# A change to a kernel

A Trainium2 kernel in Tile. Each change is traced through the code before it is run; then its result is given, and at the end why.

## The inputs

From the reference program:

~~~python
D_MODEL = 1024
BATCH = 1
SEQ = 512
DEPTH = 2
CHUNK = 64
Q_BLOCK = 128
PLE_DIM = 256
D_FF = 2816
EPS = 1e-6
SSD_HEADS = 16
SSD_HEAD_DIM = 64
D_SSM = SSD_HEADS * SSD_HEAD_DIM
SSD_GROUPS = 2
SSD_HEADS_PER_GROUP = SSD_HEADS // SSD_GROUPS
SSD_STATE = 128
CONV_WIDTH = 4
CONV_DIM = D_SSM + 2 * SSD_GROUPS * SSD_STATE
MLA_HEADS = 8
QK_NOPE_DIM = 128
QK_ROPE_DIM = 64
V_HEAD_DIM = 128
Q_LORA_RANK = 384
KV_LORA_RANK = 256
D_MLA = MLA_HEADS * V_HEAD_DIM
D_MIX = D_SSM + D_MLA
ROPE_THETA = 10000.0
IN_WIDTHS = (D_SSM, CONV_DIM, SSD_HEADS, Q_LORA_RANK, KV_LORA_RANK, QK_ROPE_DIM)
D_IN_PROJ = D_SSM + CONV_DIM + SSD_HEADS + Q_LORA_RANK + KV_LORA_RANK + QK_ROPE_DIM
kernel_name = "hybrid_ssd_mla_macaron_ple"
~~~

The reference program's inputs, by name, type and shape:

~~~text
x: float32 [1, 512, 1024]
p: float32 [2, 1, 512, 256]
positions: int32 [1, 512]
ffn1_norm: float32 [2, 1024]
ffn1_w_in: float32 [2, 1024, 5632]
ffn1_w_out: float32 [2, 2816, 1024]
mix_norm: float32 [2, 1024]
w_in_mix: float32 [2, 1024, 3280]
conv_w: float32 [2, 4, 1536]
conv_b: float32 [2, 1536]
dt_bias: float32 [2, 16]
a_log: float32 [2, 16]
d_skip: float32 [2, 16]
ssd_norm: float32 [2, 1024]
q_a_norm: float32 [2, 384]
w_q_b: float32 [2, 384, 1536]
kv_a_norm: float32 [2, 256]
w_kv_b: float32 [2, 256, 2048]
w_out_mix: float32 [2, 2048, 1024]
ffn2_norm: float32 [2, 1024]
ffn2_w_in: float32 [2, 1024, 5632]
ffn2_w_out: float32 [2, 2816, 1024]
ple_norm: float32 [2, 1024]
w_ple_gate: float32 [2, 1024, 1024]
w_ple_proj: float32 [2, 256, 1024]
final_norm: float32 [1024]
~~~

## The kernel

This version passes the check below. Parts that the changes do not touch are left out, as marked.

~~~python
from collections import deque
from contextlib import ExitStack
import concourse.bass as bass
import concourse.tile as tile
from concourse import mybir
from concourse._compat import with_exitstack
from concourse.masks import make_identity
F32 = mybir.dt.float32
F32R = mybir.dt.float32r
BF16 = mybir.dt.bfloat16
I32 = mybir.dt.int32
AF = mybir.ActivationFunctionType
ALU = mybir.AluOpType
AX = mybir.AxisListType
P = 128
T = 512
NC4 = T // P
D = 1024
KD = D // P
FF = 2816
KF = FF // P
EPS = 1e-6
HS = 16
DSSM = 1024
CONV = 1536
QL = 384
KVL = 256
HM = 8
O_XBC = 1024
O_DT = O_XBC + CONV
O_QA = O_DT + HS
O_KV = O_QA + QL
O_KR = O_KV + KVL
SCALE = 192.0 ** -0.5
NEG = -1e30
NSLOT = 76
NRAW = 3
NW = 3
LOOK_DMA = 5
LOOK_SPLIT = 2
TWO_PI = 6.283185307179586
# ... lines 42 to 44 left out
class _Buf:
    __slots__ = ("ap", "tag", "pool")
    def __init__(self, ap, tag, pool):
        self.ap, self.tag, self.pool = ap, tag, pool
    def __getitem__(self, k):
        return self.ap[k]
    @property
    def f(self):
        return self.ap if self.ap.dtype == F32 else self.ap.bitcast(F32)
class _Slots:
    def __init__(self, pool, n, prefix):
        self.pool, self.free, self.n, self.low = pool, deque(f"{prefix}{i}" for i in range(n)), 0, n
    def get(self, dt=F32, shape=(P, T)):
        assert self.free, "no buffer is free"
        tag = self.free.popleft()
        self.low = min(self.low, len(self.free))
        self.n += 1
        return _Buf(self.pool.tile(list(shape), dt, tag=tag, name=f"{tag}_{self.n}"), tag, self)
    def put(self, *bufs):
        for b in bufs:
            self.free.append(b.tag)
@with_exitstack
def kernel_body(ctx: ExitStack, tc: tile.TileContext, a: dict, out: bass.AP):
    nc = tc.nc
    L = a["ffn1_norm"].shape[0]
    const = ctx.enter_context(tc.tile_pool(name="const", bufs=1))
    slots = _Slots(ctx.enter_context(tc.tile_pool(name="slots", bufs=1)), NSLOT, "s")
    banks = _Slots(
        ctx.enter_context(tc.tile_pool(name="banks", bufs=1, space=bass.MemoryType.PSUM)), 8, "b"
    )
    p_raw = ctx.enter_context(tc.tile_pool(name="p_raw", bufs=NRAW))
    p_hi = ctx.enter_context(tc.tile_pool(name="p_hi", bufs=NW))
    p_lo = ctx.enter_context(tc.tile_pool(name="p_lo", bufs=NW))
    small = ctx.enter_context(tc.tile_pool(name="small", bufs=2))
    def S(dt=F32, shape=(P, T)):
        return slots.get(dt, shape)
    def B(shape=(P, T)):
        return banks.get(F32, shape)
    uid = [0]
    def sm(tag, shape, dt=F32, bufs=None):
        uid[0] += 1
        return small.tile(list(shape), dt, tag=tag, name=f"{tag}_{uid[0]}", bufs=bufs)
    mm = nc.tensor.matmul
    tr = nc.tensor.transpose
    V = nc.vector
    A = nc.scalar
    G = nc.gpsimd
    units = []
    def unit(key, nk, cols, *loads):
        units.append((key, nk, cols, loads))
    def kview(w, k0, nk, c0, n):
        return w[k0 * P:(k0 + nk) * P, c0:c0 + n].rearrange("(k p) f -> p k f", p=P)
    def plan_ffn(i, nm, w_in, w_out):
        for f in range(KF):
            unit((i, nm, "g", f), KD, P, (None, kview(w_in, 0, KD, f * P, P)))
            unit((i, nm, "u", f), KD, P, (None, kview(w_in, 0, KD, FF + f * P, P)))
        for m in range(KD):
            for k0 in range(0, KF, 8):
                nk = min(8, KF - k0)
                unit((i, nm, "o", m, k0), nk, P, (None, kview(w_out, k0, nk, m * P, P)))
    def plan_in(i, key, c0):
        unit((i, key), KD, P, (None, kview(a["w_in_mix"][i], 0, KD, c0, P)))
    def plan_z(i, g):
        for k0 in range(0, KD, 2):
            unit((i, "z", g, k0), 2, 512, (None, kview(a["w_in_mix"][i], k0, 2, g * 512, 512)))
    def plan_qk(i, h):
        unit((i, "qn", h), 3, P, (None, kview(a["w_q_b"][i], 0, 3, h * 192, P)))
        unit((i, "kn", h), 2, P, (None, kview(a["w_kv_b"][i], 0, 2, h * 256, P)))
    def plan_rv(i, q):
        wq = a["w_q_b"][i].rearrange("(k p) (h e) -> p k h e", p=P, e=192)
        unit((i, "qr", q), 3, 256,
             *[((k, h), wq[:, k, 4 * q + h, 128:192]) for k in range(3) for h in range(4)])
        wk = a["w_kv_b"][i].rearrange("(k p) (h e) -> p k h e", p=P, e=256)
        unit((i, "v", q), 2, 512,
             *[((k, None), wk[:, k, 4 * q:4 * q + 4, 128:256]) for k in range(2)])
    def plan_so(i, m):
        unit((i, "so", m), 8, P, (None, kview(a["w_out_mix"][i], 0, 8, m * P, P)))
    def plan_mo(i, q, m2):
        unit((i, "mo", q, m2), 4, 256, (None, kview(a["w_out_mix"][i], 8 + 4 * q, 4, m2 * 256, 256)))
    def plan_layer(i):
        plan_ffn(i, "f1", a["ffn1_w_in"][i], a["ffn1_w_out"][i])
        w = a["w_in_mix"][i]
        unit((i, "dr"), KD, 80,
             (slice(0, 16), kview(w, 0, KD, O_DT, HS)), (slice(16, 80), kview(w, 0, KD, O_KR, 64)))
        for j in (8, 9, 10, 11):
            plan_in(i, ("x", j), O_XBC + j * P)
        for j in range(4):
            plan_in(i, ("x", j), O_XBC + j * P)
        plan_z(i, 0)
        for j in range(4, 8):
            plan_in(i, ("x", j), O_XBC + j * P)
        plan_z(i, 1)
        for j in range(3):
            plan_in(i, ("q", j), O_QA + j * P)
        for j in range(2):
            plan_in(i, ("kv", j), O_KV + j * P)
        plan_rv(i, 0)
        plan_qk(i, 0)
        plan_qk(i, 1)
        for m in range(8):
            plan_so(i, m)
            if m == 1:
                plan_qk(i, 2)
            if m == 3:
                plan_qk(i, 3)
        plan_rv(i, 1)
        plan_qk(i, 4)
        plan_qk(i, 5)
        for m2 in range(4):
            plan_mo(i, 0, m2)
            if m2 == 0:
                plan_qk(i, 6)
                plan_qk(i, 7)
        for m2 in range(4):
            plan_mo(i, 1, m2)
        plan_ffn(i, "f2", a["ffn2_w_in"][i], a["ffn2_w_out"][i])
        for m in range(KD):
            unit((i, "pg", m), KD, P, (None, kview(a["w_ple_gate"][i], 0, KD, m * P, P)))
            unit((i, "pp", m), 2, P, (None, kview(a["w_ple_proj"][i], 0, 2, m * P, P)))
    for i in range(L):
        plan_layer(i)
    loaded, split = [], []
    def load_one():
        key, nk, cols, loads = units[len(loaded)]
        raw = p_raw.tile([P, 1024], F32, tag="raw", name=f"raw{len(loaded)}")
        v = raw[:, :nk * cols].rearrange("p (k f) -> p k f", k=nk)
        for where, src in loads:
            if where is None:
                dst = v
            elif isinstance(where, slice):
                dst = v[:, :, where]
            else:
                k, h = where
                if h is None:
                    dst = v[:, k].rearrange("p (h e) -> p h e", h=4)
                else:
                    dst = v[:, k, h * 64:(h + 1) * 64]
            nc.sync.dma_start(out=dst, in_=src)
        loaded.append((raw, nk, cols))
    def split_one():
        j = len(split)
        while len(loaded) <= j:
            load_one()
        raw, nk, cols = loaded[j]
        n = nk * cols
        hi = p_hi.tile([P, 1024], F32R, tag="hi", name=f"hi{j}")
        lo = p_lo.tile([P, 1024], F32R, tag="lo", name=f"lo{j}")
        A.copy(hi[:, :n], raw[:, :n])
        V.tensor_tensor(lo[:, :n], raw[:, :n], hi[:, :n].bitcast(F32), op=ALU.subtract)
        loaded[j] = None
        split.append((hi[:, :n].rearrange("p (k f) -> p k f", k=nk),
                      lo[:, :n].rearrange("p (k f) -> p k f", k=nk)))
    taken = [0]
    def weights(key):
        j = taken[0]
        assert units[j][0] == key, (units[j][0], key)
        taken[0] += 1
        while len(loaded) < min(j + 1 + LOOK_DMA, len(units)):
            load_one()
        while len(split) < min(j + 1 + LOOK_SPLIT, len(units)):
            split_one()
        got, split[j] = split[j], None
        return got
    ident = const.tile([P, P], F32, name="ident")
    make_identity(nc, ident)
    ones = const.tile([P, P], F32, name="ones")
    V.memset(ones, 1.0)
    half = const.tile([P, 16], F32, name="half")
    V.memset(half, -0.5)
    x0 = []
    for q in range(4):
        s0, s1 = S(), S()
        for hf, s in enumerate((s0, s1)):
            nc.sync.dma_start(
                out=s.ap.rearrange("p (c f) -> p c f", c=NC4),
                in_=a["x"][0, :, (2 * q + hf) * P:(2 * q + hf + 1) * P].rearrange("(c p) f -> p c f", p=P))
        x0 += [s0, s1]
    vecs = []
    VR = {"ffn1_norm": 0, "mix_norm": 8, "ffn2_norm": 16, "ple_norm": 24, "conv_b": 32, "conv_w": 44,
          "q_a_norm": 92, "kv_a_norm": 95, "final": 97}
    for i in range(L):
        vr = const.tile([P, P], F32, name=f"vr{i}")
        if i == 0:
            V.memset(vr, 0.0)
        else:
            G.memset(vr, 0.0)
        for nm, n in (("ffn1_norm", 8), ("mix_norm", 8), ("ffn2_norm", 8), ("ple_norm", 8), ("conv_b", 12),
                      ("q_a_norm", 3), ("kv_a_norm", 2)):
            A.dma_start(out=vr[VR[nm]:VR[nm] + n, :], in_=a[nm][i].rearrange("(k p) -> k p", p=P))
        A.dma_start(out=vr[44:92, :], in_=a["conv_w"][i].rearrange("w (j p) -> (w j) p", p=P))
        A.dma_start(out=vr[97:105, :], in_=a["final_norm"].rearrange("(k p) -> k p", p=P))
        vecs.append(vr)
    hb = []
    for i in range(L):
        row = {}
        for nm in ("dt_bias", "a_log", "d_skip"):
            t = const.tile([P, HS], F32, name=f"{nm}{i}")
            A.dma_start(out=t, in_=a[nm][i:i + 1, :].to_broadcast([P, HS]))
            row[nm] = t
        hb.append(row)
    inv = const.tile([P, 32], F32, name="inv")
    A.dma_start(out=inv, in_=a["rope_inv"][0:1, :].to_broadcast([P, 32]))
    pos_i = const.tile([4, P], I32, name="pos_i")
    A.dma_start(out=pos_i, in_=a["positions"].rearrange("b (c p) -> (b c) p", p=P))
    tri = const.tile([P, P], F32, name="tri")
    stri = const.tile([P, P], F32, name="stri")
    G.affine_select(out=tri, in_=ones, compare_op=ALU.is_ge, fill=0.0, base=0, pattern=[[1, P]],
                    channel_multiplier=-1)
    G.affine_select(out=stri, in_=ones, compare_op=ALU.is_gt, fill=0.0, base=0, pattern=[[-1, P]],
                    channel_multiplier=1)
    stri_r = const.tile([P, P], F32R, name="stri_r")
    V.tensor_copy(stri_r, stri)
    mk_l = const.tile([P, P], BF16, name="mk_l")
    mk_r = const.tile([P, P], BF16, name="mk_r")
    G.memset(mk_l, 0.0)
    G.memset(mk_r, 0.0)
    G.memset(mk_l[0:1, 0:64], 1.0)
    G.memset(mk_r[0:1, 64:128], NEG)
    vec = []
    for i in range(L):
        t = const.tile([P, P], F32, name=f"vec{i}")
        vec.append(t)
    def make_vec(i):
        b = B()
        tr(b[:, :P], vecs[i], ident)
        A.copy(vec[i], b[:, :P])
        banks.put(b)
    def vcol(i, nm, k):
        c = VR[nm] + k
        return vec[i][:, c:c + 1]
    def acc_wx(b, w, X, k0=0, first=True, last=True, cs=slice(None)):
        hi, lo = w
        nk = hi.shape[1]
        for kk in range(nk):
            xh, xl = X[k0 + kk]
            st, en = first and kk == 0, last and kk == nk - 1
            mm(b, lhsT=hi[:, kk, cs], rhs=xh, start=st, stop=False)
            mm(b, lhsT=hi[:, kk, cs], rhs=xl, start=False, stop=False)
            mm(b, lhsT=lo[:, kk, cs], rhs=xh, start=False, stop=en)
    def acc_xw(b, w, kk, xp, c, first, last):
        hi, lo = w
        xh, xl = xp
        cs = slice(c * P, (c + 1) * P)
        mm(b, lhsT=xh[:, cs], rhs=hi[:, kk], start=first, stop=False)
        mm(b, lhsT=xl[:, cs], rhs=hi[:, kk], start=False, stop=False)
        mm(b, lhsT=xh[:, cs], rhs=lo[:, kk], start=False, stop=last)
    def halves(src, hi, lo):
        A.copy(hi, src)
        V.tensor_tensor(lo, src, hi.bitcast(F32), op=ALU.subtract)
    class Norm:
        def __init__(self, n, gain=None, dim=D):
            self.n, self.gain, self.dim, self.k, self.X, self.acc = n, gain, dim, 0, [], None
        def add(self, src, operand=True):
            k = self.k
            self.k += 1
            if operand:
                hi, lo = S(F32R), S(F32R)
                w = self.gain(k)
                A.activation(hi.ap, src, AF.Copy, scale=w)
                V.scalar_tensor_tensor(out=lo.ap, in0=src, scalar=w, in1=hi.f, op0=ALU.mult, op1=ALU.subtract)
                self.X.append((hi, lo))
            else:
                y = S()
                A.activation(y.ap, src, AF.Copy, scale=self.gain(k))
                self.X.append(y)
            if self.acc is None:
                self.acc = S()
                A.activation(self.acc.ap, src, AF.Square)
            else:
                sq = S()
                A.activation(sq.ap, src, AF.Square)
                V.tensor_tensor(self.acc.ap, self.acc.ap, sq.ap, op=ALU.add)
                slots.put(sq)
        @property
        def ops(self):
            return [(h.ap, l.ap) for h, l in self.X]
        def stats(self, prior=None):
            b = B()
            bv = b.ap.rearrange("p (c e) -> p c e", c=8)
            for c in range(NC4):
                mm(bv[:, c, :], lhsT=self.acc[:, c * P:(c + 1) * P], rhs=ones[:, :64], start=True, stop=True)
            slots.put(self.acc)
            v = sm("nv", [P, NC4], bufs=4)
            if prior is None:
                V.tensor_scalar(v, bv[:, 0:NC4, 0], 1.0 / self.dim, EPS, op0=ALU.mult, op1=ALU.add)
            else:
                r2 = sm("nr2", [P, NC4], bufs=4)
                V.tensor_tensor(r2, prior, prior, op=ALU.mult)
                V.tensor_tensor(v, bv[:, 0:NC4, 0], r2, op=ALU.mult)
                V.tensor_scalar(v, v, 1.0 / self.dim, EPS, op0=ALU.mult, op1=ALU.add)
            banks.put(b)
            r = sm("nr", [P, NC4], bufs=6)
            G.tensor_tensor(r, v, half[:, :NC4], op=ALU.pow)
            if prior is not None:
                r3 = sm("nr", [P, NC4], bufs=6)
                V.tensor_tensor(r3, r, prior, op=ALU.mult)
                r = r3
            self.r = r
        def spread(self):
            b = B()
            for c in range(NC4):
                tr(b[:, c * P:(c + 1) * P], self.r[:, c:c + 1].to_broadcast([P, P]), ident)
            self.rb = S()
            A.copy(self.rb.ap, b.ap)
            banks.put(b)
        def drop(self):
            for h, l in self.X:
                slots.put(h, l)
            if self.rb is not None:
                slots.put(self.rb)
        rb = None
    def gain(i, nm):
        return lambda k: vcol(i, nm, k)
    h = []
    def ffn(i, nm, norm, nxt):
        hid = []
        def evac(bg, bu):
            g, u = S(), S()
            V.tensor_tensor(g.ap, bg.ap, norm.rb.ap, op=ALU.mult)
            banks.put(bg)
            A.activation(g.ap, g.ap, AF.Silu)
            V.tensor_tensor(u.ap, bu.ap, norm.rb.ap, op=ALU.mult)
            banks.put(bu)
            V.tensor_tensor(g.ap, g.ap, u.ap, op=ALU.mult)
            slots.put(u)
            hi, lo = S(F32R), S(F32R)
            halves(g.ap, hi.ap, lo.ap)
            slots.put(g)
            hid.append((hi, lo))
        X = norm.ops
        held = []
        for f in range(KF):
            bg, bu = B(), B()
            acc_wx(bg.ap, weights((i, nm, "g", f)), X)
            if f == 1:
                norm.spread()
            acc_wx(bu.ap, weights((i, nm, "u", f)), X)
            if f == 0:
                norm.stats()
            held.append((bg, bu))
            if f >= 1:
                for pair in held:
                    evac(*pair)
                held = []
        norm.drop()
        H = [(p.ap, q.ap) for p, q in hid]
        for m in range(KD):
            b = B()
            for k0 in range(0, KF, 8):
                acc_wx(b.ap, weights((i, nm, "o", m, k0)), H, k0, k0 == 0, k0 + 8 >= KF)
            V.scalar_tensor_tensor(out=h[m].ap, in0=b.ap, scalar=0.5, in1=h[m].ap, op0=ALU.mult, op1=ALU.add)
            banks.put(b)
            nxt.add(h[m].ap)
        for p, q in hid:
            slots.put(p, q)
    cos2 = const.tile([P, NC4, 2, 32], F32, name="cos2")
    sin2 = const.tile([P, NC4, 2, 32], F32, name="sin2")
    def rope_tables():
        pf = sm("pf", [4, P], bufs=1)
        V.tensor_copy(pf, pos_i)
        b = B()
        tr(b[:, 0:4], pf, ident[0:4, 0:4])
        post = sm("post", [P, 4], bufs=1)
        V.tensor_copy(post, b[:, 0:4])
        banks.put(b)
        s = S()
        ang, n, r, w = (s[:, k * 128:(k + 1) * 128] for k in range(4))
        for c in range(NC4):
            V.tensor_scalar(ang[:, c * 32:(c + 1) * 32], inv, post[:, c:c + 1], None, op0=ALU.mult)
        big = 12582912.0
        V.tensor_scalar(n, ang, 1.0 / TWO_PI, big, op0=ALU.mult, op1=ALU.add)
        V.tensor_scalar(n, n, big, None, op0=ALU.subtract)
        V.scalar_tensor_tensor(out=r, in0=n, scalar=-C1, in1=ang, op0=ALU.mult, op1=ALU.add)
        V.scalar_tensor_tensor(out=r, in0=n, scalar=-C2, in1=r, op0=ALU.mult, op1=ALU.add)
        V.scalar_tensor_tensor(out=r, in0=n, scalar=-C3, in1=r, op0=ALU.mult, op1=ALU.add)
        V.tensor_scalar(r, r, 3.1415925, -3.1415925, op0=ALU.min, op1=ALU.max)
        rv = r.rearrange("p (c e) -> p c e", c=NC4)
        A.activation(sin2[:, :, 0, :], rv, AF.Sin)
        A.activation(w, r, AF.Sin, scale=0.5)
        V.tensor_scalar(sin2[:, :, 1, :], sin2[:, :, 0, :], -1.0, None, op0=ALU.mult)
        V.tensor_tensor(w, w, w, op=ALU.mult)
        wv = w.rearrange("p (c e) -> p c e", c=NC4)
        V.tensor_scalar(cos2[:, :, 0, :], wv, -2.0, 1.0, op0=ALU.mult, op1=ALU.add)
        V.tensor_copy(cos2[:, :, 1, :], cos2[:, :, 0, :])
        slots.put(s)
    def rotate(src, cosv, sinv, n):
        t1, t2 = S(), S()
        v1 = t1[:, :n * 64].rearrange("p (n e) -> p n e", n=n)
        v2 = t2[:, :n * 64].rearrange("p (n e) -> p n e", n=n)
        V.tensor_tensor(v1, src, cosv, op=ALU.mult)
        V.tensor_tensor(v2, src, sinv, op=ALU.mult)
        G.tensor_tensor(v1[:, :, 0:32], v1[:, :, 0:32], v2[:, :, 32:64], op=ALU.add)
        G.tensor_tensor(v1[:, :, 32:64], v1[:, :, 32:64], v2[:, :, 0:32], op=ALU.add)
        slots.put(t2)
        return t1, v1
    def merge(dense, sparse, every):
        due = every
        for dt in dense:
            due -= dt
            while sparse is not None and due <= 0:
                due += every
                if next(sparse, None) is None:
                    sparse = None
        if sparse is not None:
            for _ in sparse:
                pass
    def mixer(i, norm, nxt):
        X = norm.ops
# ... lines 453 to 456 left out
        def in_group(key):
            b = B()
            acc_wx(b.ap, weights((i, key)), X)
            return b
# ... lines 461 to 466 left out
        def conv_a(j, b):
            x, y = S(), S()
            V.tensor_tensor(x.ap, b.ap, norm.rb.ap, op=ALU.mult)
            banks.put(b)
            wc = lambda t: vcol(i, "conv_w", t * 12 + j)
            A.activation(y.ap, x.ap, AF.Identity, bias=vcol(i, "conv_b", j), scale=wc(3))
            for s in (1, 2, 3):
                V.scalar_tensor_tensor(out=y[:, s:], in0=x[:, :T - s], scalar=wc(3 - s), in1=y[:, s:],
                                       op0=ALU.mult, op1=ALU.add)
            slots.put(x)
            A.activation(y.ap, y.ap, AF.Silu)
            return y
# ... lines 479 to 491 left out
        def over_c(t):
            return t[:, None, :].to_broadcast([P, NC4, HS])
        s16 = [P, NC4, HS]
        z0 = sm("d_z", s16)
        V.tensor_tensor(z0, dv[:, :, 0:16], over_c(hrow["dt_bias"]), op=ALU.add)
        mx = sm("d_m", s16)
        V.tensor_scalar(mx, z0, 0.0, None, op0=ALU.max)
        V.scalar_tensor_tensor(out=z0, in0=z0, scalar=0.0, in1=mx, op0=ALU.min, op1=ALU.subtract)
        e = sm("d_e", s16)
        A.activation(e, z0, AF.Exp)
        eA = sm("d_a", [P, HS])
        A.activation(eA, hrow["a_log"], AF.Exp)
        u = sm("d_u", s16)
        V.tensor_scalar(u, e, 1.0, None, op0=ALU.add)
        ln = sm("d_l", s16)
        A.activation(ln, u, AF.Ln)
        V.scalar_tensor_tensor(out=e, in0=u, scalar=1.0, in1=e, op0=ALU.subtract, op1=ALU.subtract)
        V.reciprocal(u, u)
        V.tensor_tensor(e, e, u, op=ALU.mult)
        V.tensor_tensor(ln, ln, e, op=ALU.subtract)
        dt = sm("d_dt", s16)
        V.tensor_tensor(dt, ln, mx, op=ALU.add)
        dA = sm("d_dA", s16)
        V.tensor_scalar(eA, eA, -1.0, None, op0=ALU.mult)
        V.tensor_tensor(dA, dt, over_c(eA), op=ALU.mult)
        dAh, dAl = sm("d_dAh", s16, F32R), sm("d_dAl", s16, F32R)
        halves(dA, dAh, dAl)
# ... lines 519 to 523 left out
        b = B()
        for k, tm in enumerate((tri, stri, ones)):
            mm(b[:, k * 64:(k + 1) * 64], lhsT=tm, rhs=dA.rearrange("p c e -> p (c e)"), start=True, stop=True)
        b10 = in_group(("x", 10))
        dec = sm("d_dec", [P, 3, NC4, HS])
        A.activation(dec.rearrange("p k c e -> p (k c e)"), b[:, 0:192], AF.Exp)
        banks.put(b)
        ea, dte, cd = dec[:, 0], dec[:, 1], dec[:, 2]
        Ct[0] = conv_a(10, b10)
        b11 = in_group(("x", 11))
        Ct[1] = conv_a(11, b11)
        def c_rows(t):
            return t.rearrange("p c j e -> p c (j e)")
        kt, kv_ = rotate(dv[:, :, 16:80], c_rows(cos2), c_rows(sin2), NC4)
        slots.put(drt)
        kd = [S(F32R), S(F32R)]
        kdv = [t.ap.rearrange("p (c j e) -> p c j e", c=NC4, j=2) for t in kd]
        for j in range(2):
            A.copy(kdv[0][:, :, j], kv_)
            V.tensor_tensor(kdv[1][:, :, j], kv_, kdv[0][:, :, j].bitcast(F32), op=ALU.subtract)
        slots.put(kt)
        def key_rows():
            st["kr"] = []
            for t in kd:
                b = B()
                for c in range(NC4):
                    tr(b[:, c * P:(c + 1) * P], t.f[:, c * P:(c + 1) * P], ident)
                r = S(F32R)
                A.copy(r.ap, b.ap)
                banks.put(b)
                slots.put(t)
                st["kr"].append(r)
        def x_tile(j):
            b = in_group(("x", j))
            return conv_a(j, b)
        zs = [[None] * NC4, [None] * NC4]
        def z_dense(g):
            bz = [B() for _ in range(NC4)]
            for k0 in range(0, KD, 2):
                w = weights((i, "z", g, k0))
                for kk in range(2):
                    for c in range(NC4):
                        acc_xw(bz[c].ap, w, kk, X[k0 + kk], c, k0 + kk == 0, k0 + kk == KD - 1)
                    yield 2.6
            for c in range(NC4):
                zs[g][c] = S()
                A.activation(zs[g][c].ap, bz[c].ap, AF.Silu, scale=norm.r[:, c:c + 1])
                banks.put(bz[c])
        def hv(t):
            return t.rearrange("p (e d) -> p e d", d=64)
        def hb8(t, c, g):
            return t[:, c, g * 8:(g + 1) * 8, None].to_broadcast([P, 8, 64])
        yT = []
        def ssd(g, xc):
            b = B()
            for c in range(NC4):
                tr(b[:, c * P:(c + 1) * P], Bt[g][:, c * P:(c + 1) * P], ident)
            Bk = S()
            A.copy(Bk.ap, b.ap)
            banks.put(b)
            yield 1
            b = B()
            for c in range(NC4):
                cs = slice(c * P, (c + 1) * P)
                mm(b[:, cs], lhsT=Bt[g][:, cs], rhs=Ct[g][:, cs], start=True, stop=True)
            cb = S()
            cbv = cb.ap.rearrange("p (c e) -> p c e", c=NC4)
            V.tensor_tensor(cbv, b.ap.rearrange("p (c e) -> p c e", c=NC4),
                            tri[:, None, :].to_broadcast([P, NC4, P]), op=ALU.mult)
            banks.put(b)
            slots.put(Bt[g])
            yield 1
            xdt, xsd, xde = [], [], []
            for c in range(NC4):
                b = B()
                for j in range(4):
                    tr(b[:, j * P:(j + 1) * P], xc[j][:, c * P:(c + 1) * P], ident)
                t, d = S(), S()
                V.tensor_tensor(hv(t.ap), hv(b.ap), hb8(dt, c, g), op=ALU.mult)
                V.tensor_tensor(hv(d.ap), hv(b.ap),
                                hrow["d_skip"][:, g * 8:(g + 1) * 8, None].to_broadcast([P, 8, 64]), op=ALU.mult)
# ... lines 605 to 613 left out
            def seg_rows(c, q):
                sh, sl = S(F32R), S(F32R)
                hs = slice(g * 8 + q * 4, g * 8 + q * 4 + 4)
                tb = tri[:, None, :].to_broadcast([P, 4, P])
                for eng, s, d in ((V, sh, dAh), (G, sl, dAl)):
                    eng.tensor_tensor(s.ap.rearrange("p (e l) -> p e l", e=4), tb,
                                      d.bitcast(F32)[:, c, hs, None].to_broadcast([P, 4, P]), op=ALU.mult)
                return sh, sl
            def seg(c, rows):
                sh, sl = rows
                b = B()
                mm(b.ap, lhsT=stri_r, rhs=sh.ap, start=True, stop=False)
                mm(b.ap, lhsT=stri_r, rhs=sl.ap, start=False, stop=True)
                slots.put(sh, sl)
                M = S()
                A.activation(M.ap, b.ap, AF.Exp)
                banks.put(b)
                mv = M.ap.rearrange("p (e l) -> p e l", e=4)
                V.tensor_tensor(mv, mv, cbv[:, c, None, :].to_broadcast([P, 4, P]), op=ALU.mult)
                return M
# ... lines 634 to 659 left out
            def scaled(c, r):
                t = xsd[c]
                V.scalar_tensor_tensor(out=t.ap, in0=t.ap, scalar=r, in1=wn[g].ap, op0=ALU.mult, op1=ALU.mult)
            late = None
            for n, (c, q) in enumerate(todo):
# ... lines 665 to 690 left out
                for hh in range(8):
                    M = Ms[c, hh // 4]
# ... lines 693 to 713 left out
        for _ in z_dense(0):
# ... lines 715 to 717 left out
        def dense_b():
            for j in range(4, 8):
                b = B()
                w = weights((i, ("x", j)))
                for k in range(KD):
                    acc_wx(b.ap, (w[0][:, k:k + 1], w[1][:, k:k + 1]), X, k, k == 0, k == KD - 1)
                    if k % 2:
                        yield 1.3
                xc1.append(conv_a(j, b))
            yield from z_dense(1)
# ... lines 728 to 730 left out
        def dense_c():
            for nm, nn, cnt in (("q", qn, 3), ("kv", kn, 2)):
                for j in range(cnt):
                    b = B()
                    w = weights((i, (nm, j)))
                    for k in range(KD):
                        acc_wx(b.ap, (w[0][:, k:k + 1], w[1][:, k:k + 1]), X, k, k == 0, k == KD - 1)
                        if k % 2:
                            yield 1.3
                    nn.add(b.ap)
                    banks.put(b)
                if nm == "kv":
                    qn.stats(norm.r)
            sq = sm("sq", [P, NC4])
            V.tensor_scalar(sq, qn.r, SCALE, None, op0=ALU.mult)
# ... lines 746 to 748 left out
        merge(dense_c(), ssd(1, xc1), 1.0)
        kn.stats(norm.r)
        norm.drop()
        Q, Kv = qn.ops, kn.ops
        qh, kh, qrow, vv = {}, {}, {}, {}
        def dense_rv(q):
            w = weights((i, "qr", q))
            q2 = []
            for c in range(NC4):
                b = B()
                for k in range(3):
                    acc_xw(b[:, :256], w, k, Q[k], c, k == 0, k == 2)
                rc = cos2[:, c].rearrange("p j e -> p (j e)")[:, None, :].to_broadcast([P, 4, 64])
                rs = sin2[:, c].rearrange("p j e -> p (j e)")[:, None, :].to_broadcast([P, 4, 64])
                t, tv = rotate(b[:, :256].rearrange("p (n e) -> p n e", n=4), rc, rs, 4)
                banks.put(b)
                s = S(F32R)
                sv = s.ap.rearrange("p (n j e) -> p n j e", n=4, j=2)
                A.copy(sv[:, :, 0], tv)
                V.tensor_tensor(sv[:, :, 1], tv, sv[:, :, 0].bitcast(F32), op=ALU.subtract)
                slots.put(t)
                q2.append(s)
                yield 1.0
            if kn.rb is None:
                kn.spread()
            w = weights((i, "v", q))
            for c in range(NC4):
                b = B()
                for k in range(2):
                    acc_xw(b.ap, w, k, Kv[k], c, k == 0, k == 1)
                hi, lo = S(F32R), S(F32R)
                r = kn.r[:, c:c + 1]
                A.activation(hi.ap, b.ap, AF.Copy, scale=r)
                V.scalar_tensor_tensor(out=lo.ap, in0=b.ap, scalar=r, in1=hi.f, op0=ALU.mult, op1=ALU.subtract)
                banks.put(b)
                vv[q, c] = (hi, lo)
                yield 1.3
            for n in range(4):
                b = B()
                for c in range(NC4):
                    tr(b[:, c * P:(c + 1) * P], q2[c].f[:, n * P:(n + 1) * P], ident)
                s = S(F32R)
                A.copy(s.ap, b.ap)
                banks.put(b)
                qrow[4 * q + n] = s
            slots.put(*q2)
            yield 0.9
        def dense_qk(hd):
            b = B()
            acc_wx(b.ap, weights((i, "qn", hd)), Q)
            hi, lo = S(F32R), S(F32R)
            halves(b.ap, hi.ap, lo.ap)
            banks.put(b)
            qh[hd] = (hi, lo)
            yield 1.9
            b = B()
            acc_wx(b.ap, weights((i, "kn", hd)), Kv)
            t = S()
            V.tensor_tensor(t.ap, b.ap, kn.rb.ap, op=ALU.mult)
            banks.put(b)
            hi, lo = S(F32R), S(F32R)
# ... lines 810 to 813 left out
        def scores(hd, qb):
# ... lines 815 to 818 left out
            kr = st["kr"]
            mm(b[:, :n], lhsT=ql[0][:, qs], rhs=kl[0][:, :n], start=True, stop=False)
            mm(b[:, :n], lhsT=ql[0][:, qs], rhs=kl[1][:, :n], start=False, stop=False)
            mm(b[:, :n], lhsT=ql[1][:, qs], rhs=kl[0][:, :n], start=False, stop=False)
            mm(b[:, :n], lhsT=qrow[hd][:, qs], rhs=kr[0][:, :n], start=False, stop=False)
            mm(b[:, :n], lhsT=qrow[hd][:, qs], rhs=kr[1][:, :n], start=False, stop=False)
            mm(b[:, n - P:n], lhsT=mk_l, rhs=mk_r, start=False, stop=True)
            m = sm("a_m", [P, 1], bufs=4)
            V.tensor_reduce(out=m, in_=b[:, :n], axis=AX.X, op=ALU.max)
# ... lines 828 to 835 left out
            V.tensor_scalar(pr[:, :n], pr[:, :n], ri, None, op0=ALU.mult)
            return pr
        place = {0: (0, 0), 1: (1, 0), 2: (2, 0), 3: (1, 384)}
        order = {0: (0,), 1: (0, 1), 2: (0, 2, 1), 3: (0, 2, 1, 3)}
# ... lines 840 to 879 left out
            def behind():
                hd, qb, pr = pend.popleft()
                if qb == 0:
                    pts[hd] = [[S(F32R) for _ in range(3)] for _ in range(2)]
                flip(hd, qb, pr, pts[hd])
                if qb == NC4 - 1:
                    done.append(hd)
            def value():
                hd = done.popleft()
                values(hd, pts.pop(hd))
# ... lines 890 to 906 left out
        def add_h(m, b):
            V.tensor_tensor(h[m].ap, b.ap, h[m].ap, op=ALU.add)
            banks.put(b)
        def dense_so():
            Y = [(p.ap, q.ap) for p, q in yT]
# ... lines 912 to 925 left out
        def dense_mo(q, last):
            O = [tuple(t.ap for t in mo[4 * q + n]) for n in range(4)]
# ... lines 928 to 941 left out
        def run(gen):
            for _ in gen:
                pass
# ... lines 945 to 951 left out
        merge(dense_mo(0, False), attend(range(4, 8)), 1.3)
        qn.drop()
        kn.drop()
        slots.put(*st["kr"])
        run(dense_mo(1, True))
    def ple_load(i):
        ps = [S(), S()]
        for k in range(2):
            nc.sync.dma_start(out=ps[k].ap.rearrange("p (c f) -> p c f", c=NC4),
                              in_=a["p"][i, 0, :, k * P:(k + 1) * P].rearrange("(c p) f -> p c f", p=P))
        return ps
    def ple(i, norm, nxt, ps, last):
        pT = []
        for k in range(2):
            b = B()
            for c in range(NC4):
                tr(b[:, c * P:(c + 1) * P], ps[k][:, c * P:(c + 1) * P], ident)
            hi, lo = S(F32R), S(F32R)
            halves(b.ap, hi.ap, lo.ap)
            banks.put(b)
            slots.put(ps[k])
            pT.append((hi, lo))
        X = norm.ops
        Y = [(p.ap, q.ap) for p, q in pT]
        def evac(m, bg, bp):
            g = S()
            V.tensor_tensor(g.ap, bg.ap, norm.rb.ap, op=ALU.mult)
            banks.put(bg)
            A.activation(g.ap, g.ap, AF.Sigmoid)
            V.tensor_tensor(g.ap, bp.ap, g.ap, op=ALU.mult)
            banks.put(bp)
            V.tensor_tensor(h[m].ap, h[m].ap, g.ap, op=ALU.add)
            slots.put(g)
            nxt.add(h[m].ap, operand=not last)
        held = []
        for m in range(KD):
            bg, bp = B(), B()
            acc_wx(bg.ap, weights((i, "pg", m)), X)
            if m == 0:
                norm.stats()
            acc_wx(bp.ap, weights((i, "pp", m)), Y)
            held.append((m, bg, bp))
            if m == 1:
                norm.spread()
            if m >= 1:
                for t in held:
                    evac(*t)
                held = []
        norm.drop()
        for p, q in pT:
            slots.put(p, q)
    if True:
        make_vec(0)
        n1 = Norm(KD, gain(0, "ffn1_norm"))
        for m in range(KD):
            b = B()
            for c in range(NC4):
                tr(b[:, c * P:(c + 1) * P], x0[m][:, c * P:(c + 1) * P], ident)
            t = S()
            V.tensor_copy(t.ap, b.ap)
            banks.put(b)
            slots.put(x0[m])
            h.append(t)
            n1.add(t.ap)
        for i in range(1, L):
            make_vec(i)
        rope_tables()
        nxt = n1
        for i in range(L):
            nm = Norm(KD, gain(i, "mix_norm"))
            ffn(i, "f1", nxt, nm)
            n2 = Norm(KD, gain(i, "ffn2_norm"))
            mixer(i, nm, n2)
            n3 = Norm(KD, gain(i, "ple_norm"))
            ps = ple_load(i)
            ffn(i, "f2", n2, n3)
            last = i == L - 1
            nxt = Norm(KD, gain(i, "final") if last else gain(i + 1, "ffn1_norm"))
            ple(i, n3, nxt, ps, last)
        nxt.stats()
        for c in range(NC4):
            for hf in range(2):
                b = B()
                for j in range(4):
                    tr(b[:, j * P:(j + 1) * P], nxt.X[hf * 4 + j][:, c * P:(c + 1) * P], ident)
                o = S()
                if hf:
                    V.tensor_scalar(o.ap, b.ap, nxt.r[:, c:c + 1], None, op0=ALU.mult)
                else:
                    A.activation(o.ap, b.ap, AF.Copy, scale=nxt.r[:, c:c + 1])
                banks.put(b)
                nc.sync.dma_start(out=out[0, c * P:(c + 1) * P, hf * 512:(hf + 1) * 512], in_=o.ap)
                slots.put(o)
    assert taken[0] == len(units)
_INS = ['x', 'p', 'positions', 'ffn1_norm', 'ffn1_w_in', 'ffn1_w_out', 'mix_norm', 'w_in_mix', 'conv_w', 'conv_b',
        'dt_bias', 'a_log', 'd_skip', 'ssd_norm', 'q_a_norm', 'w_q_b', 'kv_a_norm', 'w_kv_b', 'w_out_mix',
        'ffn2_norm', 'ffn2_w_in', 'ffn2_w_out', 'ple_norm', 'w_ple_gate', 'w_ple_proj', 'final_norm']
def kernel(**inputs):
    import numpy as _np
    import concourse.bacc as _bacc
    import concourse.tile as _tile
    from concourse import mybir as _mybir
    from concourse.bass_utils import run_bass_kernel_spmd as _run
    nc = _bacc.Bacc("TRN2", target_bir_lowering=False, num_devices=1)
    arrays, aps = {}, {}
    host = {name: _np.ascontiguousarray(inputs[name]) for name in _INS}
    host["rope_inv"] = (10000.0 ** (-_np.arange(0, 64, 2) / 64.0)).astype(_np.float32)[None, :]
    for name, v in host.items():
        arrays[f"in_{name}_dram"] = v
        aps[name] = nc.dram_tensor(f"in_{name}_dram", v.shape, _mybir.dt.from_np(v.dtype), kind="ExternalInput").ap()
    shape = host["x"].shape
    o = nc.dram_tensor("out_0_dram", shape, _mybir.dt.float32, kind="ExternalOutput").ap()
    with _tile.TileContext(nc) as tc:
        kernel_body(tc, aps, o)
    r = _run(nc, [arrays], core_ids=[0])
    return r.results[0]["out_0_dram"]
~~~

## The check

Each version is built for the chip and then run in the instruction-level simulator with its race detector on. The run must end, and the outputs must be finite and agree with the reference within bounds. A version can fail by a data race, a semaphore race, a deadlock, NaN or inf, wrong values, a read of memory that it has not written, or a refusal by the build. The simulator fills memory that was never written with NaN and refuses most reads of bytes that still belong to an earlier tile. Tile gives a tile its slot at its first write; tiles of one tag take their slots in the order in which the code first writes them, while other ready work may be reordered; a deadlock over slots is found when the kernel is built. The race detector takes semaphore waits and drains, with what follows from them, as order. Queue order serves between TensorE's matmuls and transposes, except in the row-tile case below; on another engine it does not order a compute instruction's write after an earlier compute instruction's read, whatever the distance. It also counts as data races, when nothing orders them, two engines on one PSUM bank and 32-partition quadrant, reads included; two matmuls from different row tiles of one tiling mode into one bank and quadrant; and two Pool instructions in which different Q7 cores both read or both write the same 16 partitions, the cores being counted from each operand's start partition. A wait on an engine's compute instruction covers its earlier compute instructions. Most reads of SBUF or PSUM bytes last written under another tensor's name are refused, padding included.

## Change 1, to the kernel above

~~~diff
--- before.py
+++ after.py
@@ -78,8 +78,8 @@
     small = ctx.enter_context(tc.tile_pool(name="small", bufs=2))
     def S(dt=F32, shape=(P, T)):
         return slots.get(dt, shape)
-    def B(shape=(P, T)):
-        return banks.get(F32, shape)
+    def B(dt=F32):
+        return banks.get(dt)
     uid = [0]
     def sm(tag, shape, dt=F32, bufs=None):
         uid[0] += 1
@@ -164,7 +164,11 @@
     for i in range(L):
         plan_layer(i)
     loaded, split = [], []
+    later = deque()
     def load_one():
+        for _ in range(3):
+            if later:
+                later.popleft()()
         key, nk, cols, loads = units[len(loaded)]
         raw = p_raw.tile([P, 1024], F32, tag="raw", name=f"raw{len(loaded)}")
         v = raw[:, :nk * cols].rearrange("p (k f) -> p k f", k=nk)
@@ -181,6 +185,8 @@
                     dst = v[:, k, h * 64:(h + 1) * 64]
             nc.sync.dma_start(out=dst, in_=src)
         loaded.append((raw, nk, cols))
+    def small_load(out, in_):
+        later.append(lambda: nc.sync.dma_start(out=out, in_=in_))
     def split_one():
         j = len(split)
         while len(loaded) <= j:
@@ -207,45 +213,47 @@
         return got
     ident = const.tile([P, P], F32, name="ident")
     make_identity(nc, ident)
+    ident_r = const.tile([P, P], F32R, name="ident_r")
+    V.tensor_copy(ident_r, ident)
     ones = const.tile([P, P], F32, name="ones")
     V.memset(ones, 1.0)
     half = const.tile([P, 16], F32, name="half")
     V.memset(half, -0.5)
+    gain0 = const.tile([KD, P], F32, name="gain0")
+    nc.sync.dma_start(out=gain0, in_=a["ffn1_norm"][0].rearrange("(k p) -> k p", p=P))
     x0 = []
-    for q in range(4):
-        s0, s1 = S(), S()
-        for hf, s in enumerate((s0, s1)):
-            nc.sync.dma_start(
-                out=s.ap.rearrange("p (c f) -> p c f", c=NC4),
-                in_=a["x"][0, :, (2 * q + hf) * P:(2 * q + hf + 1) * P].rearrange("(c p) f -> p c f", p=P))
-        x0 += [s0, s1]
+    for m in range(KD):
+        t = S()
+        nc.sync.dma_start(out=t.ap.rearrange("p (c f) -> p c f", c=NC4),
+                          in_=a["x"][0, :, m * P:(m + 1) * P].rearrange("(c p) f -> p c f", p=P))
+        x0.append(t)
+        if m == 3:
+            load_one()
+    load_one()
     vecs = []
     VR = {"ffn1_norm": 0, "mix_norm": 8, "ffn2_norm": 16, "ple_norm": 24, "conv_b": 32, "conv_w": 44,
           "q_a_norm": 92, "kv_a_norm": 95, "final": 97}
     for i in range(L):
         vr = const.tile([P, P], F32, name=f"vr{i}")
-        if i == 0:
-            V.memset(vr, 0.0)
-        else:
-            G.memset(vr, 0.0)
+        G.memset(vr, 0.0)
         for nm, n in (("ffn1_norm", 8), ("mix_norm", 8), ("ffn2_norm", 8), ("ple_norm", 8), ("conv_b", 12),
                       ("q_a_norm", 3), ("kv_a_norm", 2)):
-            A.dma_start(out=vr[VR[nm]:VR[nm] + n, :], in_=a[nm][i].rearrange("(k p) -> k p", p=P))
-        A.dma_start(out=vr[44:92, :], in_=a["conv_w"][i].rearrange("w (j p) -> (w j) p", p=P))
-        A.dma_start(out=vr[97:105, :], in_=a["final_norm"].rearrange("(k p) -> k p", p=P))
+            small_load(vr[VR[nm]:VR[nm] + n, :], a[nm][i].rearrange("(k p) -> k p", p=P))
+        small_load(vr[44:92, :], a["conv_w"][i].rearrange("w (j p) -> (w j) p", p=P))
+        small_load(vr[97:105, :], a["final_norm"].rearrange("(k p) -> k p", p=P))
         vecs.append(vr)
     hb = []
     for i in range(L):
         row = {}
         for nm in ("dt_bias", "a_log", "d_skip"):
             t = const.tile([P, HS], F32, name=f"{nm}{i}")
-            A.dma_start(out=t, in_=a[nm][i:i + 1, :].to_broadcast([P, HS]))
+            small_load(t, a[nm][i:i + 1, :].to_broadcast([P, HS]))
             row[nm] = t
         hb.append(row)
     inv = const.tile([P, 32], F32, name="inv")
-    A.dma_start(out=inv, in_=a["rope_inv"][0:1, :].to_broadcast([P, 32]))
+    small_load(inv, a["rope_inv"][0:1, :].to_broadcast([P, 32]))
     pos_i = const.tile([4, P], I32, name="pos_i")
-    A.dma_start(out=pos_i, in_=a["positions"].rearrange("b (c p) -> (b c) p", p=P))
+    small_load(pos_i, a["positions"].rearrange("b (c p) -> (b c) p", p=P))
     tri = const.tile([P, P], F32, name="tri")
     stri = const.tile([P, P], F32, name="stri")
     G.affine_select(out=tri, in_=ones, compare_op=ALU.is_ge, fill=0.0, base=0, pattern=[[1, P]],
@@ -295,6 +303,9 @@
         def __init__(self, n, gain=None, dim=D):
             self.n, self.gain, self.dim, self.k, self.X, self.acc = n, gain, dim, 0, [], None
         def add(self, src, operand=True):
+            self.add_operand(src, operand)
+            self.add_square(src)
+        def add_operand(self, src, operand=True):
             k = self.k
             self.k += 1
             if operand:
@@ -307,6 +318,7 @@
                 y = S()
                 A.activation(y.ap, src, AF.Copy, scale=self.gain(k))
                 self.X.append(y)
+        def add_square(self, src):
             if self.acc is None:
                 self.acc = S()
                 A.activation(self.acc.ap, src, AF.Square)
@@ -347,26 +359,24 @@
             self.rb = S()
             A.copy(self.rb.ap, b.ap)
             banks.put(b)
-        def drop(self):
+        def drop(self, rb=True):
             for h, l in self.X:
                 slots.put(h, l)
-            if self.rb is not None:
+            if rb and self.rb is not None:
                 slots.put(self.rb)
         rb = None
     def gain(i, nm):
         return lambda k: vcol(i, nm, k)
     h = []
-    def ffn(i, nm, norm, nxt):
+    def ffn(i, nm, norm, nxt, start=lambda: None):
         hid = []
         def evac(bg, bu):
-            g, u = S(), S()
+            g = S()
             V.tensor_tensor(g.ap, bg.ap, norm.rb.ap, op=ALU.mult)
             banks.put(bg)
             A.activation(g.ap, g.ap, AF.Silu)
-            V.tensor_tensor(u.ap, bu.ap, norm.rb.ap, op=ALU.mult)
+            V.tensor_tensor(g.ap, bu.ap, g.ap, op=ALU.mult)
             banks.put(bu)
-            V.tensor_tensor(g.ap, g.ap, u.ap, op=ALU.mult)
-            slots.put(u)
             hi, lo = S(F32R), S(F32R)
             halves(g.ap, hi.ap, lo.ap)
             slots.put(g)
@@ -376,25 +386,30 @@
         for f in range(KF):
             bg, bu = B(), B()
             acc_wx(bg.ap, weights((i, nm, "g", f)), X)
-            if f == 1:
+            if f == 0:
+                start()
+                norm.stats()
+            if f == 2:
                 norm.spread()
             acc_wx(bu.ap, weights((i, nm, "u", f)), X)
-            if f == 0:
-                norm.stats()
             held.append((bg, bu))
-            if f >= 1:
+            if f >= 2:
                 for pair in held:
                     evac(*pair)
                 held = []
-        norm.drop()
+        norm.drop(rb=False)
         H = [(p.ap, q.ap) for p, q in hid]
         for m in range(KD):
             b = B()
             for k0 in range(0, KF, 8):
                 acc_wx(b.ap, weights((i, nm, "o", m, k0)), H, k0, k0 == 0, k0 + 8 >= KF)
-            V.scalar_tensor_tensor(out=h[m].ap, in0=b.ap, scalar=0.5, in1=h[m].ap, op0=ALU.mult, op1=ALU.add)
-            banks.put(b)
+            t = S()
+            V.scalar_tensor_tensor(out=t.ap, in0=b.ap, scalar=0.5, in1=norm.rb.ap, op0=ALU.mult, op1=ALU.mult)
+            banks.put(b)
+            V.tensor_tensor(h[m].ap, h[m].ap, t.ap, op=ALU.add)
+            slots.put(t)
             nxt.add(h[m].ap)
+        slots.put(norm.rb)
         for p, q in hid:
             slots.put(p, q)
     cos2 = const.tile([P, NC4, 2, 32], F32, name="cos2")
@@ -545,11 +560,11 @@
         def key_rows():
             st["kr"] = []
             for t in kd:
-                b = B()
+                b = B(F32R)
                 for c in range(NC4):
-                    tr(b[:, c * P:(c + 1) * P], t.f[:, c * P:(c + 1) * P], ident)
+                    tr(b[:, c * P:(c + 1) * P], t[:, c * P:(c + 1) * P], ident_r)
                 r = S(F32R)
-                A.copy(r.ap, b.ap)
+                A.copy(r.ap, b.f)
                 banks.put(b)
                 slots.put(t)
                 st["kr"].append(r)
@@ -784,11 +799,11 @@
                 vv[q, c] = (hi, lo)
                 yield 1.3
             for n in range(4):
-                b = B()
+                b = B(F32R)
                 for c in range(NC4):
-                    tr(b[:, c * P:(c + 1) * P], q2[c].f[:, n * P:(n + 1) * P], ident)
+                    tr(b[:, c * P:(c + 1) * P], q2[c][:, n * P:(n + 1) * P], ident_r)
                 s = S(F32R)
-                A.copy(s.ap, b.ap)
+                A.copy(s.ap, b.f)
                 banks.put(b)
                 qrow[4 * q + n] = s
             slots.put(*q2)
@@ -1001,25 +1016,32 @@
         for p, q in pT:
             slots.put(p, q)
     if True:
-        make_vec(0)
-        n1 = Norm(KD, gain(0, "ffn1_norm"))
+        b = B()
+        tr(b[:, :KD], gain0, ident[0:KD, 0:KD])
+        g0 = const.tile([P, KD], F32, name="g0")
+        V.tensor_copy(g0, b[:, :KD])
+        banks.put(b)
+        n1 = Norm(KD, lambda k: g0[:, k:k + 1])
         for m in range(KD):
             b = B()
             for c in range(NC4):
                 tr(b[:, c * P:(c + 1) * P], x0[m][:, c * P:(c + 1) * P], ident)
+            n1.add_operand(b.ap)
             t = S()
-            V.tensor_copy(t.ap, b.ap)
+            (A.copy if m % 2 else V.tensor_copy)(t.ap, b.ap)
             banks.put(b)
             slots.put(x0[m])
             h.append(t)
-            n1.add(t.ap)
-        for i in range(1, L):
-            make_vec(i)
-        rope_tables()
+        def start():
+            for t in h:
+                n1.add_square(t.ap)
+            for i in range(L):
+                make_vec(i)
+            rope_tables()
         nxt = n1
         for i in range(L):
             nm = Norm(KD, gain(i, "mix_norm"))
-            ffn(i, "f1", nxt, nm)
+            ffn(i, "f1", nxt, nm, *([] if i else [start]))
             n2 = Norm(KD, gain(i, "ffn2_norm"))
             mixer(i, nm, n2)
             n3 = Norm(KD, gain(i, "ple_norm"))
~~~

### Trace

1. The diff, hunk by hunk.
 - `B` takes a dtype instead of a shape; PSUM tiles keep (P, T).
 - A deque `later`; `load_one` pops up to three closures from it before each weight DMA.
 - `small_load` appends a DMA closure instead of issuing it.
 - New const tiles `ident_r` [128,128] F32R and `gain0` [8,128]; x loads go one slot each, with `load_one()` after m == 3 and after the loop.
 - `vr0`, `vr1`, `hb`, `inv`, `pos_i` are now loaded through `small_load`; `vr0` is cleared on Pool.
 - `Norm.add` is split into `add_operand` and `add_square`; `drop` gains an `rb` flag.
 - `ffn`: new `start` hook, `stats` earlier, `spread` at f == 2, evacuation held to f == 2, `rb` moved past the second matmul.
 - `key_rows` and `dense_rv` transpose in F32R.
 - The prologue uses `g0`; `make_vec` and `rope_tables` move into `start`.

2. `B(dt)`. `banks.get(dt)` uses the default shape (P, T), which is 2 KiB per partition for F32 or F32R, one bank. Printed callers pass nothing or F32R. Closed by `def get(self, dt=F32, shape=(P, T))`.

3. F32R transposes. `tr(b[:, ...], t[:, ...], ident_r)` has input, identity and output all F32R, and the Trainium skill's PSUM page says a transpose writes the input dtype. `ident_r` is written by `V.tensor_copy(ident_r, ident)` before use. `b.f` bitcasts to F32 for the read, and `A.copy(r.ap, b.f)` writes a 4-byte SBUF tile. The values were already rounded to F32R by the writers of `kd` and `q2`. No fault is visible in the printed lines.

4. Gain for the first norm. `gain0` is [8,128], loaded by a direct sync DMA; `tr(b[:, :KD], gain0, ident[0:KD, 0:KD])` gives [128,8], and `V.tensor_copy(g0, ...)` writes it before `n1.add_operand` reads `g0[:, k:k+1]`. The gain path therefore does not need the deferred loads.

5. Bank count in `ffn`. At f = 0 two banks are held; `make_vec`, `rope_tables` and `stats` each take one more and return it, so at most three are live. At f = 1 four are held. At f = 2 six are held, and `spread` takes a seventh before evacuation. There are eight. From f = 3 each pair is evacuated at once. `spread` needs `self.r`, set by `stats` at f = 0, and `rb` exists before `evac`. The assert "no buffer is free" does not trip for banks.

6. Algebra of `rb`. The reference form is sum W·(silu(g·rb)·(u·rb)). `rb` depends only on the token column, so multiplying the result by 0.5·rb gives the same value. `V.scalar_tensor_tensor(... in0=b.ap, scalar=0.5, in1=norm.rb.ap ...)` has one PSUM input and one SBUF input, as does `V.tensor_tensor(g.ap, bu.ap, g.ap, ...)`; the limit of one PSUM tensor input is kept. `norm.drop(rb=False)` followed by `slots.put(norm.rb)` after the m loop frees it once.

7. Split of `add`. `add_operand` raises `self.k`; `add_square` builds `acc`. For `n1`, `acc` is built only in `start()`, which the code places directly before `norm.stats()`. The `h` tiles are still unmodified then, since the updates to `h[m]` come after the f loop. Closed.

8. Deferred loads: is each closure issued before its reader is traced? The queue order is:
 - layer 0: seven vectors, `conv_w`, `final_norm`: closures 1 to 9;
 - layer 1: the same: closures 10 to 18;
 - `hb`: three for each of two layers: 19 to 24;
 - `inv`: 25; `pos_i`: 26.
 The two early calls of `load_one()` sit in and after the x loop, above every `small_load(...)` call, so `if later` is false and they pop nothing. `len(loaded)` is 2 afterwards.

9. First trip of the FFN. `weights((0,"f1","g",0))` has j = 0 and runs `while len(loaded) < min(j + 1 + LOOK_DMA, len(units))`, that is until 6. From 2 this is four calls, popping 4 × 3 = 12 closures. The split loop runs to 3 and finds its units loaded, so it pops nothing. Then `if f == 0: start()` runs, before `weights` for ("u", 0). Closures 13 to 26 are still in the deque.

10. What `start` reads. `make_vec(0)` reads `vr0`, whose nine loads are issued. `make_vec(1)` reads `vr1`, of which only `ffn1_norm`, `mix_norm` and `ffn2_norm` (10 to 12) are issued; the other rows hold the zeros of `G.memset(vr, 0.0)`. Later DMAs to `vr1` cannot reach `vec[1]`, because `make_vec(1)` is called only here. So layer 1's `ple_norm`, `conv_b`, `conv_w`, `q_a_norm`, `kv_a_norm` and `final` columns would be zero, which is a wrong-value fault by itself.

11. `rope_tables()` next executes `V.tensor_copy(pf, pos_i)`. The only writer of `pos_i` is closure 26, still undelivered; there is no memset of it. Likewise `V.tensor_scalar(ang..., inv, ...)` reads `inv`, whose writer is closure 25. Could a later load be ordered ahead? Dependencies follow the order in which the code issues the instructions, so the later DMA is a write after this read, not its producer. Tile also assigns the slot at the first write, and that write comes after the read. The read therefore has no written bytes behind it.

12. Rest of the deferred queue. The next `weights` call pops three per new load: 13–15 with ("u",0), up to 26 after five more loads, well before the mixer reads `hb`. Only `vr1`, `inv` and `pos_i` are reached too early.

13. Weighing. Steps 10 and 11 both hold on every schedule, since they follow from Python order alone. The zeroed columns of `vec[1]` would show only at the output comparison, whereas the read of `pos_i` with no earlier write is met at the build or at the start of the run. Whether the build stops on it through a missing slot, or the simulator refuses it, is not decided by the printed lines; in kind it is a read of never-written memory. The forecast is failure by an unwritten read of `pos_i`, with wrong layer-1 vectors behind it.

Verdict before the run: it reads memory that it has not written, or goes out of bounds (chance of passing: 3 in 100).

### Result

The version read memory that it had not written, or went out of bounds.

~~~text
RuntimeError: Attempt to read data for sbuf tensor pos_i_120 (id: 30) accessed memory that's uninitialized
~~~

## Trying a fix

Step 11 found this fault: `pos_i_120` (id 30) is the const tile `pos_i`, which `rope_tables()` reads before closure 26 is popped. Step 10 gives the same slip for `vr1`. Emptying `later` at the head of `start()` mends `pos_i`, `inv` and `vr1` together.

~~~diff
--- before.py
+++ after.py
@@ -1034,4 +1034,6 @@
             h.append(t)
         def start():
+            while later:
+                later.popleft()()
             for t in h:
                 n1.add_square(t.ap)
~~~

The 14 closures left after the first `weights` call now precede `make_vec` and `rope_tables` in code order, so each read waits for its DMA, and all 26 small loads still come after the x loads. No tile, slot or bank is added. These DMAs write const tiles with slots of their own, so a deadlock is unlikely. The remaining risk is a fault hidden so far, in the F32R transposes or in left-out callers of `B`. Chance of passing: 88 in 100.

The patched version passed the check.

The run confirms that `pos_i` is now written before its read; the patched version was not run on a chip. The patch cures the fault; the data waits it adds are those of the readers on their loads, while the later weight loads now queue behind the 14 small ones. It gives up the pacing of three per `load_one()` for closures 13 to 26, issued together. By the code, calling `make_vec(1)` and `rope_tables()` only after closure 26 has been popped, but before the readers of `vec[1]`, `cos2` and `sin2`, would keep it (not run). The F32R transposes and `rb` hunks passed only together with the rest.

## Why change 1 failed

A tile's producer must be issued before its consumer in code order, because a load still held in a Python deque gives the read nothing to wait for. The passing kernel was protected by its direct `A.dma_start` calls, all issued before `make_vec` and `rope_tables()`.

A chip would give wrong results too (not run): by the code, the rotary angles would be computed from whatever lay in SBUF, and layer 1's missing gains, convolution weights and biases would be zeros.

The trace in hindsight. The forecast was right. Steps 9 and 11 decided it, and both hold. The result settles the open doubt of step 13: the report is an uninitialized read, so the build did not stop on it first. The second fault, the zeroed columns of `vec[1]` in step 10, was shown by no run of its own; by the code it is absent from the patched version, since the deque is empty before `make_vec(1)`. Step 3 spoke only for the printed lines on F32R rounding, and the patched version passed with those transposes in place.

To carry over. When a change turns direct loads into a queue drained a few at a time by another loop, for each load, count the entries drained before its own first reader is issued and compare the count with that load's position, counting drain calls made while the queue was still empty as zero.
